# A change to a kernel

A Trainium2 kernel in raw Bass. Each change is traced through the code before it is run; then its result is given, and at the end why.

## The inputs

From the reference program:

~~~python
D_MODEL = 1024
BATCH = 1
SEQ = 512
DEPTH = 1
GRID_W = 64
CTX_LEN = 256
RET_HEADS = 8
RET_QK_DIM = 64
RET_V_DIM = 128
RET_QK_WIDTH = RET_HEADS * RET_QK_DIM
RET_V_WIDTH = RET_HEADS * RET_V_DIM
CHUNK = 128
ROPE_BASE = 10000.0
FOURIER_GROUPS = 4
FOURIER_GROUP_DIM = 128
FOURIER_WIDTH = FOURIER_GROUPS * FOURIER_GROUP_DIM
Q_OFF = 0
K_OFF = Q_OFF + RET_QK_WIDTH
V_OFF = K_OFF + RET_QK_WIDTH
G_OFF = V_OFF + RET_V_WIDTH
F_OFF = G_OFF + RET_V_WIDTH
IN_COLS = F_OFF + FOURIER_WIDTH
N_BRANCHES = 2
FFN_DIM = 2816
CONV_W = 3
N_MOD = 6
EPS = 1e-6
A_GROUPS = 8
A_WIDTH = 1024
A_GROUP_DIM = A_WIDTH // A_GROUPS
N_HEADS = 16
N_KV_HEADS = 4
HEAD_DIM = 64
B_WIDTH = N_HEADS * HEAD_DIM
KV_WIDTH = N_KV_HEADS * HEAD_DIM
WINDOW = 128
BLOCK = 128
N_EXPERTS = 16
CAPACITY_FACTOR = 2
D_EXPERT = 2048
OFF_U = 0
OFF_VA = OFF_U + A_WIDTH
OFF_Q = OFF_VA + A_WIDTH
OFF_K = OFF_Q + B_WIDTH
OFF_VB = OFF_K + KV_WIDTH
OFF_GATE = OFF_VB + KV_WIDTH
_drawn_inputs = setup_inputs
def setup_inputs(seed=0):
    out = dict(first_inputs(seed))
    for name, value in second_inputs(seed + 1).items():
        if name != "x":
            out[name + "_2"] = value
    return out
def setup_inputs(seed=0):
    import zlib
    import numpy as np
    out = dict(_drawn_inputs(seed))
    spreads = {}
    factors = {'b_mod': 4.787,
     'norm1_w': 4.223,
     'b_branch_gate': 8.0,
     'norm2_w': 3.28,
     'conv_b': 8.0,
     'ctx_2': 8.0,
     'c_ctx_2': 6.144,
     'b_ada_2': 5.752,
     'norm1_g_2': 8.0,
     'b_merge_gate_2': 8.0,
     'gmlp_ln_g_2': 8.0,
     'gmlp_ln_b_2': 8.0,
     'b_spatial_2': 8.0,
     'attn_sink_2': 8.0,
     'w_proj_b_2': 3.289,
     'norm2_g_2': 8.0}
    for name, (base, spread) in spreads.items():
        noise = np.random.default_rng([zlib.crc32(name.encode()), seed]).standard_normal(out[name].shape)
        drawn = base * np.exp(spread * noise) if base else spread * noise
        out[name] = __import__('jax').numpy.asarray(drawn.astype(out[name].dtype))
    for name, factor in factors.items():
        out[name] = (out[name] * factor).astype(out[name].dtype)
    return out
~~~

## The kernel

This version passes the check below. Parts that the changes do not touch are left out, as marked.

~~~python
from contextlib import ExitStack
import numpy as np
import concourse.bass as bass
from concourse import mybir
F32 = mybir.dt.float32
F32R = mybir.dt.float32r
ALU = mybir.AluOpType
ACT = mybir.ActivationFunctionType
AX = mybir.AxisListType
P = 128
D = 1024
KT = D // P
L = 512
TT = L // P
# ... lines 15 to 28 left out
NH, NKV, HD = 16, 4, 64
UNITS = NKV * TT
# ... lines 31 to 67 left out
class Banks:
    def __init__(self):
        self.tiles, self.where, self.units = [], {}, []
    def add(self, name, by, width=1):
        if width == 2 and len(self.units) % 2:
            self.units.append(None)
        i = len(self.tiles)
        assert name not in self.where, name
        nth = sum(1 for t in self.tiles if t[1] == by) + 1
        self.tiles.append((name, by, len(self.units), nth, width))
        self.where[name] = i
        self.units += [i] * width
    def skip(self, n):
        self.units += [None] * n
# ... lines 82 to 93 left out
def plan_banks():
    b = Banks()
    def norm(tag):
        b.add(tag, "A")
        b.add((tag, "wide"), "D")
    def merge(tag):
# ... lines 100 to 105 stand in the diff
    for c in range(PE_MODS):
        b.add(("mod1", c), "A")
        b.add(("mod1", "T", c), "D")
        if c in (1, 2):
            b.skip(6)
    for i in range(8):
        if i == 4:
            b.add(("nc", "wide"), "D")
# ... lines 114 to 116 left out
    b.skip(1)
# ... lines 118 to 205 left out
def build_two_blocks(nc, x, c, ctx, w_mod, w_in, ret_decay_f, ret_decay_b, w_ret_out, w_four_out,
# ... lines 207 to 212 left out
    with es:
        def sb(name, *shape):
            return es.enter_context(nc.sbuf_tensor(name, [P, *shape], F32))
# ... lines 216 to 231 left out
        small = sb("small", 160)
        ps = es.enter_context(nc.psum_tensor("ps", [P, 8 * 512], F32))
# ... lines 234 to 236 left out
        ident = const("ident")
        eps_col = small[:, 0:1]
        def at(off, *dims, rounded=False):
            n = int(np.prod(dims))
            assert off + n <= AW, (off, n)
            v = (arena_r if rounded else arena)[:, off:off + n]
            if len(dims) == 2:
                v = v.rearrange("p (a b) -> p a b", a=dims[0])
            if len(dims) == 3:
                v = v.rearrange("p (a b c) -> p a b c", a=dims[0], b=dims[1])
            if len(dims) == 4:
                v = v.rearrange("p (a b c d) -> p a b c d", a=dims[0], b=dims[1], c=dims[2])
            return v
        def slot(i, k):
            return slots[i % SLOTS][:, :].rearrange("p (k n) -> p k n", k=k)
        names = """landed0 landed1 landed2 landed3 landed4 landed5 landed6 landed7 chunk_free tile_full freed_a freed_d consts_in
            vecs_in half_low x_squared_odd ctx_in ctx_t_in first_mods bcast_in dve_chain pool_chain ones_ready silu_ready mods_ready high_ready low_ready
            loads_turn merged_high merged_low branch_high branch_low act_high act_low h_plain
# ... lines 255 to 261 stand in the diff
            yg_ready tok_full tok_squared tok_root tok_recip out_ready rows_in mod_landed0 mod_landed1 mod_landed2""".split()
        S = {n: es.enter_context(nc.semaphore(n)) for n in names}
        FREED = {"A": S["freed_a"], "D": S["freed_d"]}
        def tile(name):
            w = banks.tiles[banks.where[name]][4]
            k = banks.bank(name)
            return ps[:, k * 512:k * 512 + 512 * w]
        filled = []
        def claim(pe, name):
            for by, count in banks.before(name):
                pe.wait_ge(FREED[by], count)
            return tile(name)
        def fill(name, last):
            assert banks.where[name] == len(filled), name
            filled.append(name)
            last.then_inc(S["tile_full"], 1)
        def wait_full(eng, name):
            eng.wait_ge(S["tile_full"], banks.where[name] + 1)
            return tile(name)
        evacuated = {"A": 0, "D": 0}
        def free(name, by, last):
            _, b, _, nth, _ = banks.tiles[banks.where[name]]
            evacuated[by] += 1
            assert b == by and nth == evacuated[by], name
            if last is None:
                nc.vector.sem_inc(FREED[by], 1)
            else:
                last.then_inc(FREED[by], 1)
        def wait_freed(eng, name):
            _, by, _, nth, _ = banks.tiles[banks.where[name]]
            eng.wait_ge(FREED[by], nth)
# ... lines 293 to 495 left out
        q2 = at(4096, KT, L)
# ... lines 497 to 540 left out
        tok_sums = small[:, 48:52]
        decay = small[:, 8:24]
        sink = small[:, 24:40]
        ea = small[:, 64:80]
        lg = small[:, 80:96]
# ... lines 546 to 553 stand in the diff
        @block.sync
        def _(sp):
            sp.dma_start(cst[:, :], consts).then_inc(S["consts_in"], 16)
# ... lines 557 to 562 left out
            for n in [first_in1] + [n for n in range(NCH) if n != first_in1]:
# ... lines 564 to 576 left out
                if order[n] == ("in1", 1):
                    sp.dma_start(ctx_rows, ctx[0].rearrange("(t p) d -> p t d", p=P)).then_inc(S["ctx_in"], 16)
                    sp.dma_start(hc, ctx_t).then_inc(S["ctx_t_in"], 16)
                    for k, v in enumerate((ret_decay_f[0], ret_decay_b[0])):
                        sp.dma_start(small[:, 8 + 8 * k:16 + 8 * k], v.partition_broadcast(P)).then_inc(S["bcast_in"], 16)
                    sp.dma_start(small[:, 24:40], attn_sink_2[0].partition_broadcast(P)).then_inc(S["bcast_in"], 16)
# ... lines 583 to 585 left out
            sp.wait_ge(S["tile_full"], banks.where["m2", "proj", "b", 1, 3] + 1)
# ... lines 587 to 630 left out
        def _(pe):
# ... lines 632 to 708 left out
            def mod_turn(tag, c):
# ... lines 710 to 714 left out
                fill((tag, "T", c), last)
            def mod_step(tag, c):
                w = slot(landed(pe, (tag, c)), KT)
                t = claim(pe, (tag, c))
# ... lines 719 to 722 left out
                fill((tag, c), last)
            def merge(tag):
                ready = 0 if tag == "m1" else FG + KT
                for i, (kind, part, nq) in enumerate(MERGE):
                    name = (tag, kind, part, nq)
                    tiles = [(*name, n) for n in range(4)]
# ... lines 729 to 734 stand in the diff
                        x = (lambda k, a, b, q=p: branch_high(tag, q, k)[:, a:b], lambda k, a, b, v=low: v[:, k, a:b])
                        kt = branches[tag][p][1]
                        if nq == 0:
# ... lines 738 to 741 left out
            def route_bias_tile():
                pe.wait_ge(S["router_in"], 16)
                t = claim(pe, "rbias")
                for k in range(KT):
                    last = pe.matmul(t[:, 0:NE], mod_cols2[:, 24 + k, 0:1].broadcast_to([P, P]), sc_pad[:, k, 0:NE],
                                     start=(k == 0), stop=(k == KT - 1))
                fill("rbias", last)
# ... lines 749 to 947 left out
            def att_scores(i, p):
                kv, n, b0, b1, nb = window(i)
                w = (b1 - b0) * P
                if i:
                    pe.wait_ge(S["exp_done"], 4 * (i - 1) + 2 * p + 2)
# ... lines 953 to 956 left out
                local.then_inc(S["as_half"], 1)
                for j in range(2):
                    for o, c in heads:
# ... lines 960 to 962 left out
                        if j:
                            pe.wait_ge(S["as_half"], 2 * i + p + 1)
# ... lines 965 to 967 left out
                        if k1 == LC:
                            last.then_inc(S["as_full"], 1)
            def att_turn(i, u):
                nb = window(i)[4]
                if u >= nb:
                    return
                pe.wait_ge(S["exp_done"], 4 * i + (4 * u + 3) // nb + 1)
                if u >= 2 and u - 2 < ACT_TURNS:
                    pe.wait_ge(S["at_kept_a"], turns_before(i, "A") + u - 1)
                elif u >= 2:
                    pe.wait_ge(S["at_kept_d"], turns_before(i, "D") + u - 1 - ACT_TURNS)
                elif u == 0 and i:
                    pe.wait_ge(S["at_kept_a"], turns_before(i, "A"))
                    pe.wait_ge(S["at_kept_d"], turns_before(i, "D"))
                if turn_bank(i, u) == 7 and u < 2 and i >= 2:
                    pe.wait_ge(S["pv_free"], i - 1)
                t = ps[:, turn_bank(i, u) * 512:(turn_bank(i, u) + 1) * 512]
                for x in range(4):
                    r, b = divmod(4 * u + x, nb)
                    last = pe.transpose(t[:, x * P:(x + 1) * P],
                                        probs2[(4 * i + r) % 6][:, b * P:(b + 1) * P], ident)
                last.then_inc(S["at_full"], 1)
            def att_values(i):
                kv, n, b0, b1, nb = window(i)
                pe.wait_ge(S["at_kept_a"], turns_before(i + 1, "A"))
                pe.wait_ge(S["at_kept_d"], turns_before(i + 1, "D"))
                if i + 1 < UNITS and turn_bank(i + 1, 3) == 7:
                    pe.wait_ge(S["at_kept_d"], turns_before(i + 1, "D") + 1)
                elif i + 1 < UNITS:
                    pe.wait_ge(S["at_kept_a"], turns_before(i + 2, "A"))
                else:
                    pe.wait_ge(S["pv_free"], i)
                t = ps[:, 7 * 512:8 * 512]
                pt = prob_ts[i % 2][:, 0:4 * nb * P].rearrange("p (a g b q) -> p g b a q", a=2, g=2, b=nb)
# ... lines 1002 to 1019 stand in the diff
            pe.wait_ge(S["kdup_ready"], 1)
            wait_freed(pe, ("vb", 2))
            wait_freed(pe, ("kc2", 0))
            wait_freed(pe, ("vc2", 0))
            for i in range(UNITS + 2):
                if i == UNITS // 2:
                    pe.wait_ge(S["kdup_ready"], 2)
                    wait_freed(pe, ("kc2", 1))
                if i < UNITS:
# ... lines 1029 to 1032 left out
                if i == UNITS:
                    pe.wait_ge(S["exp_done"], 4 * UNITS)
# ... lines 1035 to 1050 left out
            pe.wait_ge(S["pv_free"], UNITS)
# ... lines 1052 to 1234 left out
        def _(act_e):
# ... lines 1236 to 1251 left out
            def token_root(m, sums, n):
                if m:
                    act_e.wait_ge(S["recip_ready"], m)
                A(root[:, 0:n], sums[:, 0:n], ACT.Sqrt, bias=eps_col, scale=1.0 / D).then_inc(S["root_ready"], 1)
# ... lines 1256 to 1263 left out
            def norm_affine(m, dst, width, a, shift, high=None, nth=None, first=None):
                for k in range(KT + 1):
# ... lines 1266 to 1270 left out
                    if k < KT:
                        act_e.wait_ge(S["scaled"], KT * m + k + 1)
                        A(dst[:, k, 0:width], dst[:, k, 0:width], ACT.Identity, bias=shift(k), scale=a(k)).then_inc(
# ... lines 1274 to 1276 left out
            def norm_shift(m, dst, shift, high):
                for k in range(KT):
                    act_e.wait_ge(S["scaled"], KT * m + k + 1)
                    A(high(k, 0, L), dst[:, k, :], ACT.Identity, bias=shift(k)).then_inc(S["h_rounded"], 1)
            def round_h(nth, k, high, src):
                act_e.wait_ge(S["h_plain"], KT * {0: 0, 1: 1, 4: 2}[nth] + k + 1)
                A(high(k, 0, src.shape[2]), src[:, k, :], ACT.Copy).then_inc(S["h_rounded"], 1)
            issued = [0]
            def prepare(name):
                for i in next_splits(issued, name):
                    sl = landed(act_e, order[split[i]])
                    if i >= 2:
                        wait_spent(act_e, split[i - 2])
                    else:
                        i and wait_full(act_e, ("mod1", 2))
                    n = split_words(i)
                    A(slots_r[high_slot(i)][:, 0:n], slots[sl][:, 0:n], ACT.Copy).then_inc(S["high_ready"], 1)
# ... lines 1294 to 1297 left out
            def half_high(kind, i, q):
# ... lines 1299 to 1303 left out
                A(slots_r[high_slot(at_split)][:, c], slots[split[at_split] % RAW][:, c], ACT.Copy).then_inc(
# ... lines 1305 to 1323 left out
            def branch_highs(tag, p, ks):
                for k in ks:
                    A(branch_high(tag, p, k), branch_views[tag][p][:, k, :], ACT.Copy).then_inc(
                        S["branch_high"], 1)
            def merge_gates(tag, vi):
                for i, (kind, part, nq) in enumerate(MERGE):
                    if tag == "m1" and i in (1, 2, 3, 7):
                        mod_load("mod1", 10 if i == 7 else 6 + i)
                    prepare((tag, kind, part, nq))
                    if kind == "gate":
                        first = 8 if (tag == "m1") == (part == "a") else 0
                        for n in range(4):
# ... lines 1336 to 1339 left out
                                    act_e.wait_ge(S["ya_ready"], NG)
                            if i == 3 and n in (1, 2):
                                branch_highs(tag, 0, range(2 * n - 2, 2 * n))
# ... lines 1343 to 1355 stand in the diff
                        for k in range(KT):
                            act_e.wait_ge(S["merged_ready"], (0 if tag == "m1" else KT) + k + 1)
                            A(h_high[:, k, :], merge_views[tag][0][:, k, :], ACT.Copy).then_inc(S["merged_high"], 1)
            act_e.dma_start(cols[:, :, :], vectors).then_inc(S["vecs_in"], 16)
            x_tok = slots[early["x"][0]][:, :].rearrange("p (t d) -> p t d", t=TT)
            x_sums = small[:, 60:64]
            act_e.wait_ge(S["ones_ready"], 4)
            A(small[:, 4:5], eps_col, ACT.Sqrt)
# ... lines 1364 to 1391 left out
            A(ea, decay, ACT.Exp).then_inc(S["decay_exp"], 1)
            act_e.wait_ge(S["decay_ready"], 1)
            for d in range(2):
                for t in range(CT):
                    c0 = CONST["age"][0] + 2 * d + t
                    A(ctxw[:, d, t, :], lg[:, 8 * d:8 * d + 8], ACT.Exp, scale=cst[:, c0:c0 + 1]).then_inc(
# ... lines 1398 to 1406 left out
            def decayed_queries(j):
                if j:
                    act_e.wait_ge(S["qdec_ready"], 2 * j)
                A(half_decay[:, 0, :], tpos, ACT.Exp, scale=qcol[:, 0, j:j + 1]).then_inc(S["table_in"], 1)
                A(half_decay[:, 1, :], tpos, ACT.Exp, scale=qcol[:, 1, j:j + 1],
                  bias=qcol[:, 2, j:j + 1]).then_inc(S["table_in"], 1)
            def decay_table(h):
# ... lines 1414 to 1419 left out
                A(tb[:, c0:c1], tb[:, c0:c1], ACT.Exp).then_inc(S["table_exp"], 1)
            def g_high(q):
# ... lines 1422 to 1427 left out
                A(slots_r[high_slot(g_split)][:, c], slots[split[g_split] % RAW][:, c], ACT.Copy).then_inc(
# ... lines 1429 to 1440 left out
            A(carry[:, 1, :], qcol[:, 1, :], ACT.Exp, scale=-float(HALF)).then_inc(S["decay_exp"], 1)
# ... lines 1442 to 1481 left out
            for g in range(FG):
                A(sine_part[:, g, 1:NYQ], wait_full(act_e, ("z", g))[:, NYQ + 1:L], ACT.Copy).then_inc(
# ... lines 1484 to 1501 left out
            def round_act(k):
                act_e.wait_ge(S["act_ready"], k + 1 if k < FT - 2 else FT)
                A(act_high(k), act[:, k, :], ACT.Copy).then_inc(S["act_high"], 1)
# ... lines 1505 to 1526 left out
            def first_high(q):
# ... lines 1528 to 1531 left out
                A(slots_r[high_slot(first_in2)][:, c], slots[split[first_in2] % RAW][:, c], ACT.Copy).then_inc(
# ... lines 1533 to 1541 left out
            A(final_root, final_root, ACT.Sqrt, bias=eps_col).then_inc(S["final_ready"], 1)
# ... lines 1543 to 1565 left out
            for hh in range(2):
                prepare(("in2", 2 + hh))
                for t in range(TT):
                    copy_out(("va", hh, t), va[:, t, hh * 512:(hh + 1) * 512], ACT.Gelu_apprx_tanh)
                    if hh:
                        act_e.wait_ge(S["ln_stats"], t + 1)
                        A(stats[:, t, 14:15], stats[:, t, 13:14], ACT.Sqrt, bias=eps_col).then_inc(S["ln_root"], 1)
# ... lines 1573 to 1588 left out
            act_e.wait_ge(S["kdup_ready"], 1)
            t = wait_full(act_e, ("kc2", 0))
            for kv in range(2):
                for o in (0, 64):
                    last = A(kcdup[o:o + 64, kv, :], t[64 * kv:64 * kv + 64, 0:LC], ACT.Copy)
            free(("kc2", 0), "A", last)
            copy_out(("vc2", 0), vcx[:, 0, :], width=256)
            def att_exp(i, p):
                kv, n, _, _, nb = window(i)
                act_e.wait_ge(S["nm_ready"], 2 * i + p + 1)
                for g in range(2):
                    r = 2 * p + g
                    c = 3 * 512 * p + g * nb * P
                    j = 4 * i + r
                    if j >= 6:
                        before, rb = divmod(j - 6, 4)
# ... lines 1605 to 1618 stand in the diff
                  ACT.Copy).then_inc(S["at_kept_a"], 1)
            def gate_high(q):
                if q == 0:
# ... lines 1622 to 1625 left out
                last = A(slots_r[high_slot(gate_split)][:, c], slots[split[gate_split] % RAW][:, c], ACT.Copy)
# ... lines 1627 to 1629 left out
            for i in range(UNITS + 1):
                if i:
                    for u in range(ACT_TURNS):
                        att_keep(i - 1, u)
                if i < UNITS:
                    att_exp(i, 0)
# ... lines 1636 to 1644 stand in the diff
                prepare(("out2", nq))
            norm_squares(6, "n4", xT, L, lambda k: wait_freed(act_e, ("out2", k)))
            A(small[:, 5:6], eps_col, ACT.Exp)
# ... lines 1648 to 1651 left out
            A(aff[:, :, :], aff[:, :, :], ACT.Exp).then_inc(S["aff_exp"], 1)
# ... lines 1653 to 1655 left out
            free("affT", "A", A(aff_t[0:NE, :], wait_full(act_e, "affT")[0:NE, :], ACT.Copy))
# ... lines 1657 to 1662 left out
            def keep_gathered(it):
                for d in range(4):
# ... lines 1665 to 1669 left out
                    last = A(xe[:, d, :], ps[:, 6 * 512 + d * P:6 * 512 + (d + 1) * P], ACT.Identity,
                             bias=perm_cols[:, 1, r, j:j + 1], scale=perm_cols[:, 0, r, j:j + 1])
# ... lines 1672 to 1675 left out
            for it in range(PAIRS):
                free_before = LOOP_FREE + it * PAIR_CHUNKS
                if it == PAIRS - 1:
                    for i, dst in enumerate((g2_row, final_row)):
                        act_e.wait_ge(S["rows_full"], i + 1)
                        for hh in range(2):
                            A(dst[:, hh * 512:(hh + 1) * 512], ps[:, (4 + 2 * i + hh) * 512:(5 + 2 * i + hh) * 512],
                              ACT.Copy).then_inc(S["rows_kept"], 1)
                for n in range(FQ):
# ... lines 1685 to 1688 left out
                    A(hmid[:, n * 512:(n + 1) * 512], ps[:, n * 512:(n + 1) * 512], ACT.Silu).then_inc(
                        S["silu_done"], 1)
                for n in range(FQ):
                    act_e.wait_ge(S["hmt_full"], FQ * it + n + 1)
                    A(hmid_t[:, 4 * n:4 * n + 4, :].rearrange("p a b -> p (a b)"),
                      ps[:, (turned_at(it) + n) * 512:(turned_at(it) + n + 1) * 512], ACT.Copy).then_inc(
                          S["hmt_ready"], 1)
                if it + 1 < PAIRS:
                    keep_gathered(it + 1)
                    act_e.wait_ge(S["chunk_free"], free_before + PAIR_CHUNKS)
                    for hh in range(2):
                        A(y_sb[:, hh * 512:(hh + 1) * 512], ps[:, (4 + hh) * 512:(5 + hh) * 512],
                          ACT.Copy).then_inc(S["y_ready"], 1)
            A(small[:, 4:5], eps_col, ACT.Sqrt)
            for t in range(TT):
                act_e.wait_ge(S["tok_full"], 2 * t + 2)
                b = TOKEN_BANKS[t]
                A(squared[:, t, :], ps[:, b * 512:(b + 2) * 512], ACT.Square,
                  accum_out=tok_sums[:, t:t + 1]).then_inc(S["tok_squared"], 1)
                act_e.wait_ge(S["tok_squared"], t + 1)
                A(root[:, t:t + 1], tok_sums[:, t:t + 1], ACT.Sqrt, bias=eps_col, scale=1.0 / D).then_inc(
                    S["tok_root"], 1)
        @block.vector
        def _(ve):
            chained = [0]
            def link(ins):
                chained[0] += 1
                ins.then_inc(S["dve_chain"], 1)
                ve.wait_ge(S["dve_chain"], chained[0])
            def wide(v, *shape):
                return v.broadcast_to(list(shape))
            issued = [0]
            def prepare(name):
                for i in next_splits(issued, name):
                    sl, n = split[i] % RAW, split_words(i)
                    ve.wait_ge(S["high_ready"], i + 1)
                    ve.tensor_tensor(slots_r[sl][:, 0:n], slots[sl][:, 0:n],
                                     slots_r[high_slot(i)][:, 0:n].bitcast(F32), ALU.subtract).then_inc(
                        S["low_ready"], 1)
# ... lines 1728 to 1737 left out
            def low_h(nth, k, high, low, src, shift=None):
                ve.wait_ge(S["h_rounded"], KT * nth + k + 1)
                if shift is not None:
                    ve.scalar_tensor_tensor(low(k, 0, L), src[:, k, :], shift(k), high(k, 0, L).bitcast(F32),
                                            ALU.add, ALU.subtract).then_inc(S["h_ready"], 1)
                    return
                ve.tensor_tensor(low(k, 0, src.shape[2]), src[:, k, :], high(k, 0, src.shape[2]).bitcast(F32),
                                 ALU.subtract).then_inc(S["h_ready"], 1)
            both_rows = [("mod2", c) for c in range(4)]
            def mod_sum(tag, c):
# ... lines 1748 to 1750 left out
                for j in range(4):
                    if (tag, c) in both_rows:
                        ve.wait_ge(S["dve_chain"], chained[0])
                        chained[0] += 1
                        ve.scalar_tensor_tensor(products, w[:, j, :], 1.0, rows[:, 1, :], ALU.mult, ALU.mult,
                                                accum_out=cc[:, 4 * c + j, 1:2]).then_inc(S["dve_chain"], 1)
                    last = ve.scalar_tensor_tensor(w[:, j, :], w[:, j, :], 1.0, rows[:, 0, :], ALU.mult, ALU.mult,
                                                   accum_out=cc[:, 4 * c + j, 0:1])
# ... lines 1759 to 1790 left out
            def norm_recip(m, tag, width):
# ... lines 1792 to 1796 left out
                if m:
                    wait_full(ve, (norm_tags[m - 1], "wide"))
                ve.reciprocal(recip[:, 0:n], root[:, 0:n]).then_inc(S["recip_ready"], 1)
            def norm_scale(m, tag, src, dst, width, weight=None, split_h=None):
                r = wait_full(ve, (tag, "wide"))[:, 0:width]
# ... lines 1802 to 1830 left out
                free(name, "D", ve.tensor_tensor(dst.rearrange("p (h e) -> p h e", e=DV), t,
                                                 wide(negmean[:, 4:8].unsqueeze(2), P, 4, DV), ALU.add))
            def merged_rest(tag, k):
                ve.wait_ge(S["merged_high"], (0 if tag == "m1" else KT) + k + 1)
                ve.tensor_tensor(merged_low[tag][:, k, :], merge_views[tag][0][:, k, :],
                                 h_high[:, k, :].bitcast(F32), ALU.subtract).then_inc(S["merged_low"], 1)
            def branch_rest(tag, p):
                done = (0 if tag == "m1" else FG + KT) + (branches[tag][0][1] if p else 0)
                for k in range(branches[tag][p][1]):
                    ve.wait_ge(S["branch_high"], done + k + 1)
                    ve.tensor_tensor(branch_lows[tag][p][:, k, :], branch_views[tag][p][:, k, :],
                                     branch_high(tag, p, k).bitcast(F32), ALU.subtract).then_inc(
                                         S["branch_low"], 1)
            def merged_tiles(tag):
                for i, (kind, part, nq) in enumerate(MERGE):
                    p = "ab".index(part)
                    prepare((tag, kind, part, nq))
# ... lines 1848 to 1853 stand in the diff
                        branch_rest(tag, 1)
                    for n in range(4 if kind == "proj" else 0):
                        name = (tag, "proj", part, nq, n)
# ... lines 1857 to 1861 left out
                        free(name, "D", ve.tensor_tensor(v, t, v, ALU.mult))
# ... lines 1863 to 1872 left out
                    free(name, "D", ve.scalar_tensor_tensor(xT[:, n, :], t, cc[:, gate + n, 0:1], xT[:, n, :],
                                                            ALU.mult, ALU.add))
            def projected(tag, cc):
                prepare((tag, 0))
                if tag == "out2":
                    ve.wait_ge(S["router_in"], 16)
                    ve.tensor_tensor(sc_pad[:, :, NE:2 * NE], sc_pad[:, :, 0:NE],
                                     wide(scale_a[:, 2, :].unsqueeze(2), P, KT, NE), ALU.mult).then_inc(
# ... lines 1881 to 1892 left out
                free("rbias", "D", ve.tensor_copy(route_bias, wait_full(ve, "rbias")[:, 0:NE]))
# ... lines 1894 to 1898 left out
            for k in range(1, KT, 2):
                if k % 4 == 3:
                    t = k // 2
                    ve.scalar_tensor_tensor(unused[:, t, :], x_tok[:, t, :], 1.0, x_tok[:, t, :], ALU.mult, ALU.mult,
                                            accum_out=small[:, 60 + t:61 + t]).then_inc(S["x_squared_odd"], 1)
                free(("xT", k), "D", ve.tensor_copy(xT[:, k, :], wait_full(ve, ("xT", k))))
# ... lines 1905 to 1946 left out
            for d in range(2):
                for t in range(CT):
                    ve.tensor_tensor(kw[:, d, t, :].rearrange("p (h e) -> p h e", e=DK),
                                     kc[:, t, :].rearrange("p (h e) -> p h e", e=DK),
                                     wide(ctxw[:, d, t, :].unsqueeze(2), P, H1, DK), ALU.mult).then_inc(
# ... lines 1952 to 1964 left out
                        free("S", "D", ve.tensor_copy(state[:, :, :, :].rearrange("p d j e -> p (d j e)"), ss))
# ... lines 1966 to 2015 left out
            for n in range(KT):
                if n == 4:
                    prepare(("in1", 5))
# ... lines 2019 to 2023 left out
            for t in range(2):
                wait_freed(ve, ("f", t))
                b = wait_full(ve, ("f", t + 2))
                last = ve.tensor_tensor(f_tok[:, 2 + t, :], f_tok[:, t, :], b, ALU.subtract)
                if t:
                    last.then_inc(S["f_ready"], 1)
                free(("f", t + 2), "D", ve.tensor_tensor(f_sums[:, t, :], f_tok[:, t, :], b, ALU.add))
            wait_freed(ve, ("f", TT - 1))
# ... lines 2032 to 2039 stand in the diff
                t = wait_full(ve, ("z", g))
                ve.wait_ge(S["sine_kept"], g + 1)
                ve.tensor_copy(z[:, g, 0:NYQ + 1:NYQ], t[:, 0:NYQ + 1:NYQ])
                ve.tensor_tensor(z[:, g, 1:NYQ], t[:, 1:NYQ], sine_part[:, g, 1:NYQ], ALU.add)
                free(("z", g), "D", ve.tensor_tensor(z[:, g, L - 1:NYQ:-1], t[:, 1:NYQ], sine_part[:, g, 1:NYQ],
                                                     ALU.subtract))
# ... lines 2046 to 2054 left out
            def act_rest(k0):
                for k in range(k0, min(k0 + 4, FT)):
                    ve.wait_ge(S["act_high"], k + 1)
                    ve.tensor_tensor(act_low_v[:, k, :], act[:, k, :], act_high(k).bitcast(F32),
                                     ALU.subtract).then_inc(S["act_low"], 1)
# ... lines 2060 to 2155 left out
            for kv in range(NKV):
                for o in (0, 64):
                    last = ve.tensor_copy(kdup[o:o + 64, kv, :],
                                          krot[64 * (kv % 2):64 * (kv % 2) + 64, kv // 2, :])
                if kv % 2:
                    last.then_inc(S["kdup_ready"], 1)
            link(ve.tensor_scalar(nsink, sink, -1.0, None, ALU.mult))
            def att_max(i, p):
                kv, n, _, _, nb = window(i)
                c, h = 3 * 512 * p, 4 * kv + 2 * p
                ve.wait_ge(S["as_full"], 4 * i + 2 * p + 2)
                blocks, ms = slice(masked(n)[0][0], masked(n)[-1][0] + 1, 2), slice(masked(n)[0][1], masked(n)[-1][1] + 1)
                t = ps[:, c:c + 2 * nb * P].rearrange("p (g b s) -> p g b s", g=2, s=P)[:, :, blocks, :]
# ... lines 2169 to 2188 stand in the diff
                ve.wait_ge(S["at_full"], sum(window(x)[4] for x in range(i)) + u + 1)
                ve.tensor_copy(prob_ts[i % 2][:, 512 * u:512 * u + 512],
# ... lines 2191 to 2201 stand in the diff
                c = slice(q * SLOT // 4, (q + 1) * SLOT // 4)
                last = ve.tensor_tensor(slots_r[sl][:, c], slots[sl][:, c],
                                        slots_r[high_slot(gate_split)][:, c].bitcast(F32), ALU.subtract)
                if q == 3:
                    last.then_inc(S["low_ready"], 1)
            def late_context_keys():
                ve.wait_ge(S["kdup_ready"], 2)
                t = wait_full(ve, ("kc2", 1))
                for kv in (2, 3):
                    for o in (0, 64):
                        last = ve.tensor_copy(kcdup[o:o + 64, kv, :], t[64 * (kv % 2):64 * (kv % 2) + 64, 0:LC])
                free(("kc2", 1), "D", last)
            issued[0] = gate_split + 1
# ... lines 2215 to 2222 stand in the diff
                    att_keep(i - 1, 3)
                if i < UNITS:
                    att_max(i, 1)
                if 0 < i <= UNITS:
                    att_keep(i - 1, 4)
                if i >= 2:
# ... lines 2229 to 2234 stand in the diff
            wait_full(ve, ("nc2", "wide"))
            ve.reciprocal(recip[:, 0:TT], root[:, 0:TT]).then_inc(S["recip_ready"], 1)
            ve.wait_ge(S["recip_ready"], 7)
            r = wait_full(ve, "router")[:, 0:TT * NE].rearrange("p (t e) -> p t e", e=NE)
            top = rt_small[:, 0:TT]
            free("router", "D", ve.tensor_tensor(aff, r, wide(recip[:, 0:TT].unsqueeze(2), P, TT, NE), ALU.mult))
            wait_freed(ve, "router")
            link(ve.tensor_tensor(aff, aff, wide(route_bias.unsqueeze(1), P, TT, NE), ALU.add))
            link(ve.tensor_reduce(top, aff, AX.X, ALU.max))
            ve.tensor_tensor(aff, aff, wide(top.unsqueeze(2), P, TT, NE), ALU.subtract).then_inc(
                S["row_ready"], 1)
            ve.wait_ge(S["aff_exp"], 1)
            link(ve.tensor_reduce(rt_small[:, 4:8], aff, AX.X, ALU.add))
            link(ve.reciprocal(rt_small[:, 4:8], rt_small[:, 4:8]))
            ve.tensor_tensor(aff, aff, wide(rt_small[:, 4:8].unsqueeze(2), P, TT, NE), ALU.mult).then_inc(
# ... lines 2250 to 2312 left out
            for it in range(PAIRS):
# ... lines 2314 to 2317 left out
                for n in range(FQ):
# ... lines 2319 to 2323 left out
                    ve.tensor_tensor(hmid[:, n * 512:(n + 1) * 512], hmid[:, n * 512:(n + 1) * 512],
                                     ps[:, (4 + n) * 512:(5 + n) * 512], ALU.mult).then_inc(S["hm_ready"], 1)
# ... lines 2326 to 2333 left out
            for t in range(TT):
                ve.wait_ge(S["tok_root"], t + 1)
                ve.reciprocal(recip[:, t:t + 1], root[:, t:t + 1]).then_inc(S["tok_recip"], 1)
# ... lines 2337 to 2342 left out
        def _(po):
# ... lines 2344 to 2377 left out
            def table_diagonal(h):
                po.wait_ge(S["table_exp"], h + 1)
                tb = tables[h // 2 % 2][h % 2][:, P:2 * P]
                po.tensor_tensor(tb, tb, ident, ALU.add).then_inc(S["table_ready"], 1)
# ... lines 2382 to 2453 left out
def shape_constants():
# ... lines 2455 to 2468 left out
    sel = np.zeros((P, 2), f)
# ... lines 2470 to 2518 left out
    for i, rows, at in ((0, first, V1), (1, dict(w0=conv[0], w1=conv[1]), V2),
                        (2, dict(w2=conv[2], b=w["conv_b"]), V3), (3, second, V4)):
# ... lines 2521 to 2560 left out
~~~

## The check

Each version is built for the chip and then run in the instruction-level simulator with its race detector on. The run must end, and the outputs must be finite and agree with the reference within bounds. A version can fail by a data race, a semaphore race, a deadlock, NaN or inf, wrong values, a read of memory that it has not written, or a refusal by the build. The simulator fills memory that was never written with NaN and refuses most reads of bytes that still belong to an earlier tile. The race detector takes semaphore waits and drains, with what follows from them, as order. Queue order serves between TensorE's matmuls and transposes, except in the row-tile case below; on another engine it does not order a compute instruction's write after an earlier compute instruction's read, whatever the distance. It also counts as data races, when nothing orders them, two engines on one PSUM bank and 32-partition quadrant, reads included; two matmuls from different row tiles of one tiling mode into one bank and quadrant; and two Pool instructions in which different Q7 cores both read or both write the same 16 partitions, the cores being counted from each operand's start partition. A wait on an engine's compute instruction covers its earlier compute instructions. Most reads of SBUF or PSUM bytes last written under another tensor's name are refused, padding included.

## Change 1, to the kernel above

~~~diff
--- before.py
+++ after.py
@@ -100,6 +100,12 @@
         for i, (kind, part, nq) in enumerate(MERGE):
             for n in range(4):
                 b.add((tag, kind, part, nq, n), "A" if kind == "gate" else "D")
+            if (tag, i) == ("m2", 0):
+                b.add("rdenT", "A")
+                b.skip(7)
+            if (tag, i) == ("m2", 1):
+                for k in range(KT):
+                    b.add(("rden", k), "D")
     for k in range(KT):
         b.add(("xT", k), "AD"[k % 2])
     b.add(("n1", "wide"), "D")
@@ -255,7 +261,7 @@
             h_rounded h4_ready sq_ready sum_ready quarter_high final_ready root_ready ctx_squared x_squared g_quarter recip_ready scaled h_ready rope_cos rope_in q_ready kw_ready
             decay_ready qdec_ready dist_in table_in table_arg table_exp table_ready o_square g_ready
             merged_ready pair_in0 pair_in1 pair_in2 pair_in3 up_halves_in conv_mid gelu_ready act_ready ln_ready ln_stats ln_root ya_ready exp_done
-            kdup_ready as_half as_full nm_ready sink_arg sink_exp at_full at_kept_a at_kept_d
+            kdup_ready as_half as_full nm_ready sink_arg sink_exp at_full at_kept_a at_kept_d den_summed rden_high
             r_ready pv_full pv_free row_ready aff_exp router_in router_w aff_ready rank_ready sel_ready wsel_full
             wsel_ready xe_full xe_low xe_high gate_full up_full silu_done hm_ready hmt_full hmt_ready y_ready sc_full x_added
             f_ready sine_kept stored decay_exp stage2_in mod_summed half_free xe_first xe_first_kept aff_read chosen_ready rank_masked last0 last1 last2 last3 late0 late1 late2 rows_full rows_kept
@@ -546,8 +552,11 @@
         qcol = small[:, 96:108].rearrange("p (a b) -> p a b", a=3)
         ctxw = small[:, 112:144].rearrange("p (d t h) -> p d t h", d=2, t=CT)
         nsink = small[:, 64:80]
-        neg_m, den, sink_e, rden, sink_t = (small[:, 80 + 8 * j:88 + 8 * j].rearrange("p (b r) -> p b r", b=2)
-                                            for j in range(5))
+        unit_rows, unit_rows_r = at(17920, TT, 2 * NH), at(17920, TT, 2 * NH, rounded=True)
+        den, neg_m = unit_rows[:, :, 0:NH], unit_rows[:, :, NH:2 * NH]
+        rden_low, rden_high = unit_rows_r[:, :, 0:NH], unit_rows_r[:, :, NH:2 * NH]
+        head_sel = at(18048, NH, rounded=True)
+        rden_t = at(16384, L, rounded=True)
         tops = small[:, 120:124].rearrange("p (b g) -> p b g", b=2)
         negmean = at(17536, 8)
         block = es.enter_context(nc.Block())
@@ -729,6 +738,10 @@
                     if kind == "gate":
                         done = 3 if (tag, i) == ("m2", 0) else 0
                         feature_tiles(name, tiles[done:], h_parts, c0=done * P)
+                        if (tag, i) == ("m2", 0):
+                            turn_reciprocals()
+                        if (tag, i) == ("m2", 1):
+                            spread_reciprocals()
                     else:
                         p = "ab".index(part)
                         low = branch_lows[tag][p]
@@ -1002,18 +1015,23 @@
                 for b in range(nb):
                     vals = vb[:, b0 + b, :] if b < b1 - b0 else vcx[:, b - (b1 - b0), :]
                     for g in range(2):
-                        pe.matmul(t[64 * g:64 * g + 64, 0:256].rearrange("p (a q) -> p a q", a=2),
-                                  vals[:, kv * HD:(kv + 1) * HD], pt[:, g, b, :, :],
-                                  start=(b == 0), stop=(b == nb - 1))
-                pe.wait_ge(S["r_ready"], i + 1)
-                for a in range(2):
-                    for g in range(2):
-                        r = 2 * a + g
-                        last = pe.matmul(t[64 * g:64 * g + 64, 256 + a * P:256 + (a + 1) * P],
-                                         rden[:, i % 2, r:r + 1].broadcast_to([P, 64]), ident,
-                                         start=True, stop=True)
-                        if a == 1:
+                        last = pe.matmul(t[64 * g:64 * g + 64, 0:256].rearrange("p (a q) -> p a q", a=2),
+                                         vals[:, kv * HD:(kv + 1) * HD], pt[:, g, b, :, :],
+                                         start=(b == 0), stop=(b == nb - 1))
+                        if b == nb - 1:
                             last.then_inc(S["pv_full"], 1)
+            def turn_reciprocals():
+                pe.wait_ge(S["r_ready"], 1)
+                t = claim(pe, "rdenT")
+                for n in range(TT):
+                    last = pe.transpose(t[0:2 * NH, n * P:(n + 1) * P], unit_rows[:, n, :], ident)
+                fill("rdenT", last)
+            def spread_reciprocals():
+                wait_freed(pe, "rdenT")
+                for k in range(KT):
+                    sel = head_sel[0:2 * NH, 2 * k:2 * k + 2].unsqueeze(2).broadcast_to([2 * NH, 2, 64])
+                    fill(("rden", k), pe.matmul(claim(pe, ("rden", k)), sel, rden_t[0:2 * NH, :],
+                                                start=True, stop=True))
             def first_gate(n):
                 name = ("m2", *MERGE[0])
                 feature_tiles(name, [(*name, n)], h_parts, c0=n * P)
@@ -1343,13 +1361,15 @@
                             col = V1["b_gate"] + first + 4 * nq + n
                             copy_out((tag, "gate", part, nq, n), merge_views[tag]["ab".index(part)][:, 4 * nq + n, :],
                                      ACT.Sigmoid, bias=cols[:, vi, col:col + 1])
+                    if (tag, i) == ("m2", 0):
+                        free("rdenT", "A", A(rden_t[0:2 * NH, :], wait_full(act_e, "rdenT")[0:2 * NH, :], ACT.Copy))
                     if i == 3:
                         branch_highs(tag, 0, range(4, branches[tag][0][1]))
                     if i == 4:
                         if tag == "m1":
                             act_e.wait_ge(S["g_ready"], KT)
                         else:
-                            act_e.wait_ge(S["pv_free"], UNITS)
+                            wait_freed(act_e, ("rden", KT - 1))
                         branch_highs(tag, 1, range(branches[tag][1][1]))
                     if i == 7:
                         wait_full(act_e, (tag, "proj", "a", 1, 3))
@@ -1605,14 +1625,14 @@
                         nbb = window(before)[4]
                         upto = (rb * nbb + nbb - 1) // 4 + 1
                         act_e.wait_ge(S["at_full"], sum(window(x)[4] for x in range(before)) + upto)
-                    if i >= 2:
-                        act_e.wait_ge(S["r_ready"], i - 1)
+                    h = 4 * kv + r
                     A(probs2[j % 6][:, 0:nb * P], ps[:, c:c + nb * P], ACT.Exp,
-                      bias=neg_m[:, i % 2, r:r + 1], accum_out=den[:, i % 2, r:r + 1]).then_inc(S["exp_done"], 1)
-            def att_sink(i):
-                act_e.wait_ge(S["sink_arg"], i + 1)
-                act_e.wait_ge(S["exp_done"], 4 * i + 4)
-                A(sink_e[:, i % 2, :], sink_t[:, i % 2, :], ACT.Exp).then_inc(S["sink_exp"], 1)
+                      bias=neg_m[:, n, h:h + 1], accum_out=den[:, n, h:h + 1]).then_inc(S["exp_done"], 1)
+            def att_sinks():
+                act_e.wait_ge(S["sink_arg"], 1)
+                A(neg_m, neg_m, ACT.Exp).then_inc(S["sink_exp"], 1)
+                act_e.wait_ge(S["den_summed"], 1)
+                A(rden_high, den, ACT.Copy).then_inc(S["rden_high"], 1)
             def att_keep(i, u):
                 act_e.wait_ge(S["at_full"], sum(window(x)[4] for x in range(i)) + u + 1)
                 A(prob_ts[i % 2][:, 512 * u:512 * u + 512], ps[:, turn_bank(i, u) * 512:(turn_bank(i, u) + 1) * 512],
@@ -1636,9 +1656,9 @@
                     if i == 0:
                         copy_out(("vc2", 1), vcx[:, 1, :], width=256)
                     att_exp(i, 1)
-                    att_sink(i)
                 if 2 <= i < 6:
                     gate_high(i - 2)
+            att_sinks()
             act_e.wait_ge(S["pv_full"], 2 * UNITS)
             merge_gates("m2", 3)
             for nq in range(2):
@@ -1848,6 +1868,8 @@
                     if tag == "m1" and i < 4:
                         mod_sum("mod1", 6 + i)
                         mod_columns("mod1", 6 + i)
+                    if (tag, i) == ("m2", 2):
+                        scale_values()
                     if i == 3:
                         branch_rest(tag, 0)
                     if i == 4:
@@ -2032,8 +2054,8 @@
             ve.tensor_tensor(f_tok[:, 0, :], f_sums[:, 0, :], f_sums[:, 1, :], ALU.add)
             ve.tensor_tensor(f_tok[:, 1, :], f_sums[:, 0, :], f_sums[:, 1, :], ALU.subtract).then_inc(
                 S["f_ready"], 1)
+            prepare(("in1", 6))
             mod_sum("mod1", 5)
-            prepare(("in1", 6))
             mod_columns("mod1", 4)
             mod_columns("mod1", 5)
             for g in range(FG):
@@ -2169,20 +2191,24 @@
                 link(ve.tensor_tensor(t, t, wide(mask[:, ms, :].unsqueeze(1), P, 2, len(masked(n)), P), ALU.add))
                 link(ve.tensor_reduce(tops[:, p, :],
                                       ps[:, c:c + 2 * nb * P].rearrange("p (g s) -> p g s", g=2), AX.X, ALU.max))
-                if i >= 2:
-                    ve.wait_ge(S["sink_exp"], i - 1)
-                ve.scalar_tensor_tensor(neg_m[:, i % 2, 2 * p:2 * p + 2], tops[:, p, :], -1.0, nsink[:, h:h + 2],
+                ve.scalar_tensor_tensor(neg_m[:, n, h:h + 2], tops[:, p, :], -1.0, nsink[:, h:h + 2],
                                         ALU.mult, ALU.min).then_inc(S["nm_ready"], 1)
-                if p:
-                    ve.wait_ge(S["nm_ready"], 2 * i + 2)
-                    ve.tensor_tensor(sink_t[:, i % 2, :], neg_m[:, i % 2, :], sink[:, 4 * kv:4 * kv + 4],
-                                     ALU.add).then_inc(S["sink_arg"], 1)
-            def att_recip(i):
-                ve.wait_ge(S["sink_exp"], i + 1)
-                if i >= 2:
-                    ve.wait_ge(S["pv_full"], 2 * (i - 1))
-                link(ve.tensor_tensor(rden[:, i % 2, :], den[:, i % 2, :], sink_e[:, i % 2, :], ALU.add))
-                ve.reciprocal(rden[:, i % 2, :], rden[:, i % 2, :]).then_inc(S["r_ready"], 1)
+            def att_recips():
+                ve.wait_ge(S["nm_ready"], 2 * UNITS)
+                ve.wait_ge(S["exp_done"], 4 * UNITS)
+                ve.tensor_tensor(neg_m, neg_m, wide(sink.unsqueeze(1), P, TT, NH), ALU.add).then_inc(
+                    S["sink_arg"], 1)
+                ve.tensor_tensor(head_sel[0:2 * NH, :], ident[0:2 * NH, 0:NH], ident[0:2 * NH, NH:2 * NH], ALU.add)
+                ve.wait_ge(S["sink_exp"], 1)
+                link(ve.tensor_tensor(den, den, neg_m, ALU.add))
+                ve.reciprocal(den, den).then_inc(S["den_summed"], 1)
+                ve.wait_ge(S["rden_high"], 1)
+                ve.tensor_tensor(rden_low, den, rden_high.bitcast(F32), ALU.subtract).then_inc(S["r_ready"], 1)
+            def scale_values():
+                ve.wait_ge(S["pv_free"], UNITS)
+                for k in range(KT):
+                    t = wait_full(ve, ("rden", k))
+                    free(("rden", k), "D", ve.tensor_tensor(q2[:, k, :], t, q2[:, k, :], ALU.mult))
             def att_keep(i, u):
                 if u >= window(i)[4]:
                     return
@@ -2191,11 +2217,10 @@
                                ps[:, turn_bank(i, u) * 512:(turn_bank(i, u) + 1) * 512]).then_inc(S["at_kept_d"], 1)
             def att_out(i):
                 kv, n = window(i)[:2]
-                t = ps[:, 7 * 512:8 * 512].rearrange("p (m a q) -> p m a q", m=2, a=2)
-                v = q2[:, 2 * kv:2 * kv + 2, n * P:(n + 1) * P]
                 ve.wait_ge(S["pv_full"], 2 * (i + 1))
-                link(ve.tensor_copy(v, t[:, 0, :, :]))
-                ve.tensor_tensor(v, v, t[:, 1, :, :], ALU.mult).then_inc(S["pv_free"], 1)
+                ve.tensor_copy(q2[:, 2 * kv:2 * kv + 2, n * P:(n + 1) * P],
+                               ps[:, 7 * 512:7 * 512 + 256].rearrange("p (a q) -> p a q", a=2)).then_inc(
+                    S["pv_free"], 1)
             def gate_low(q):
                 sl = split[gate_split] % RAW
                 ve.wait_ge(S["high_ready"], gate_split + 1)
@@ -2215,8 +2240,6 @@
             for i in range(UNITS + 2):
                 if i == 1:
                     late_context_keys()
-                if 0 < i <= UNITS:
-                    att_recip(i - 1)
                 if i < UNITS:
                     att_max(i, 0)
                 if 0 < i <= UNITS:
@@ -2229,6 +2252,7 @@
                     att_out(i - 2)
                 if 6 <= i < 10:
                     gate_low(i - 6)
+            att_recips()
             merged_tiles("m2")
             projected("out2", mod_cols2)
             wait_freed(ve, "n4")
~~~

### Trace

1. The diff, hunk by hunk.
- `plan_banks`: adds tile `rdenT` ("A") and `skip(7)` after m2 group 0, and eight `("rden", k)` ("D") after group 1.
- New semaphores `den_summed`, `rden_high`.
- `neg_m`, `den` move from `small` to `unit_rows` = arena 17920..18047, shape [P, 4, 32]. `rden_low`, `rden_high` are the rounded view of the same words. `head_sel` = 18048..18063 and `rden_t` = 16384..16895, both rounded.
- PE `merge`: calls `turn_reciprocals` (i=0) and `spread_reciprocals` (i=1).
- PE `att_values`: broadcast matmuls and the `r_ready` wait go; `pv_full` moves to the last value matmuls. Two new functions.
- ACT `merge_gates`: copies `rdenT` out; at i=4 waits on `("rden", 7)` freed instead of `pv_free`.
- ACT `att_exp` indexes by (n, h); `att_sinks` runs once.
- DVE: `scale_values` at m2 i=2; `prepare(("in1", 6))` moves before `mod_sum("mod1", 5)`.
- DVE `att_max`, `att_recips`, `att_out` (now one copy); the per-unit `att_recip` goes.

2. Fill and free order against the plan. PE fills gate group 0, `rdenT`, group 1, rden 0..7, which is the plan's order. ACT frees `rdenT` after group 0's four tiles. `MERGE` is left out; ACT calls `branch_highs(tag, 0, ...)` at i=3, so groups 0..3 read as gates. The "D" order is then rden 0..7 before the proj tiles, and DVE calls `scale_values` at i=2. `rdenT` plus `skip(7)` is 8 units, the rden tiles 8 more, so later bank numbers keep their value mod 8. The builder's asserts hold.

3. Semaphore counts, UNITS = 16. `pv_full`: two increments per unit (g=0,1 at b=nb-1); `att_out(i)` waits 2(i+1), last 32. `nm_ready` reaches 32 and `exp_done` 64, both equal to the waits in `att_recips`. `sink_arg`, `sink_exp`, `den_summed`, `rden_high`, `r_ready` each get one increment and a wait for 1.

4. Can the tail deadlock? The chain is DVE `sink_arg`, ACT `sink_exp`, DVE `den_summed`, ACT `rden_high`, DVE `r_ready`, PE transposes. ACT's `att_sinks` follows its loop. DVE reaches `att_recips` after `att_out(15)`, which needs `pv_full` 32, hence ACT's `att_keep(15, u)`, issued in ACT's trip i=16, before `att_sinks`. In the merge, PE claims rden k after group 1; rden 4..7 land on group 1's banks, freed by ACT at i=1. DVE's `prepare` for i=0..2 precedes `scale_values` and needs ACT's `prepare` at i=2, whose `wait_spent(split[i-2])` body is left out. Chunks spent by groups 0 and 1 precede the spread, so no cycle shows in the printed lines.

5. Removed waits. ACT's `r_ready` i-1, DVE's `sink_exp` i-1 and `pv_full` 2(i-1) guarded the i%2 slots. Now each (n, h) is written once: unit (kv, n) writes columns 4kv..4kv+3 of row n. Those guards are no longer needed. Bank 7 reuse: `att_values(i)` waits on `at_kept_d` for `att_keep(i+1, 3)` or on `pv_free`; DVE's `att_out(i-1)` sits in trip i+1 and `att_keep(i+1, 3)` in trip i+2, so the copy is covered. The other branch goes through `att_turn`'s `pv_free` wait, unchanged.

6. In-place chain on `unit_rows`. DVE `neg_m += sink` waits `nm_ready` 32 (own writes) and `exp_done` 64 (ACT's bias reads). ACT Exp in place waits `sink_arg`. `den + neg_m` waits `sink_exp` and is linked before the reciprocal. ACT writes `rden_high` over `neg_m` words after `den_summed`, which covers the earlier DVE read. DVE writes `rden_low` over `den` in place after `rden_high`; ACT's read of `den` is that same instruction. Every hop has its wait.

7. `head_sel`. Written by DVE without its own increment. The later DVE instruction raises `r_ready`, which covers it, and PE waits `r_ready` before `turn_reciprocals`, ahead of the spread. Both inputs start at partition 0, one quadrant. Row p<16 gets a 1 at column p; row 16+j gets a 1 at column j. So the spread adds low and high for each head. Chunk k=2kv+a, half g holds head 4kv+2a+g = 2k+g, and `sel` takes columns 2k, 2k+1. The arithmetic is right.

8. Under which name are the bytes written and read? `at` picks `arena_r if rounded else arena`: two tensors over the same words. After `att_sinks` and `att_recips`, the last writers are `A(rden_high, den, ACT.Copy)` for columns 16..31 and `ve.tensor_tensor(rden_low, ...)` for columns 0..15, both through `unit_rows_r`, that is `arena_r`. The next reader is `pe.transpose(t[0:2 * NH, n * P:(n + 1) * P], unit_rows[:, n, :], ident)`, with `unit_rows = at(17920, TT, 2 * NH)`, that is `arena`. At n=0 it reads words 17920..17951, all last written as `arena_r`. The check refuses most reads of bytes last written under another tensor's name. The printed code reads rounded data back with `.bitcast(F32)` on the rounded view (`rden_high.bitcast(F32)`, `slots_r[...].bitcast(F32)`); the transpose does not. The declaration of `arena_r` is left out: if it is a bitcast view of `arena`, the name is shared and this read is accepted. `low_ready` writes `slots_r[sl]` over `slots[sl]` and the visible readers of `slots` follow fresh loads, so nothing printed shows a plain-name read after a rounded write. The suspicion stays open and leads to a refused read.

9. Operand legality. `sel` is the stationary operand, [32, 2, 64], column steps 1 and 0, rounded dtype, with `rden_t` [32, 512] rounded as moving; output 128 partitions by 512 fp32, one bank. The Trainium skill does not say whether a three-dimensional stationary pattern is accepted. The transpose gives [32, 128] fp32 at partition 0, four pieces in one bank, none accumulating. `scale_values` has one PSUM input.

10. Row tiles and PSUM. The K=32 spread matmuls each write their own bank from row tile 0, and each bank is claimed. `scale_values` waits `tile_full` per tile and `pv_free` 16 for its own earlier `q2` copies. ACT reads `q2` at i=4 after rden 7 is freed. Ordered.

11. Arena overlap. Other tenants of 16384..16895 and 17920..18063 are in lines left out; a clash with a live attention or merge buffer cannot be tested. The moved `prepare(("in1", 6))` waits `high_ready`; whether ACT's side depends on `mod_sum("mod1", 5)` is also left out.

12. Weighing. Counts, order and values close. The open item that the printed lines show is step 8: the first transpose in `turn_reciprocals` reads through `arena` words last written through `arena_r`, on every schedule. It depends on the two being separately named tensors, which the two names suggest. A build refusal of `sel` would come earlier but has no rule behind it; an arena clash is only possible. The forecast is a refused read at that transpose.

Verdict before the run: it reads memory that it has not written, or goes out of bounds (chance of passing: 42 in 100).

### Result

The version was refused by the build.

~~~text
AssertionError: matmul: the stationary operand (lhsT) lowers to [[18432, 32], [1, 2], [0, 64]], which must be a [K, M] pattern with exactly one free dimension (got 3 dims including the partition dim); slice or rearrange lhsT so its free dims merge (the compiler back end: "RHS AP can only have one free dimension")
  line 639, in build_two_blocks: @block.tensor
  line 1070, in _: merge("m2")
  line 744, in merge: spread_reciprocals()
  line 1033, in spread_reciprocals: fill(("rden", k), pe.matmul(claim(pe, ("rden", k)), sel, rden_t[0:2 * NH, :],
~~~

## Trying a fix

The build refuses the `lhsT` of the matmul in `spread_reciprocals`: `[[18432, 32], [1, 2], [0, 64]]` is 32 partitions, then two free dims, where the stationary operand may have one. Change 1 builds it with `head_sel[0:2 * NH, 2 * k:2 * k + 2].unsqueeze(2).broadcast_to([2 * NH, 2, 64])`. Step 1 advances to the next head column and step 0 repeats it 64 times; no single step gives both, so the dims cannot merge. A repair can give each head's 64 output partitions their own one-free-dim operand. The removed code did so, with a `[P, 64]` broadcast column into `t[64 * g:64 * g + 64, ...]`. A widened selector in memory would need 1024 arena words that the printed lines do not show as free. The Trainium skill's PSUM page says float32r matmuls force the full column group, so the half-width matmuls read both operands as fp32, like the removed ones. The other printed stationary operands have one free dim.

~~~diff
--- before.py
+++ after.py
@@ -1029,8 +1029,14 @@
             def spread_reciprocals():
                 wait_freed(pe, "rdenT")
+                sel = head_sel.bitcast(F32)
+                turned = rden_t.bitcast(F32)
                 for k in range(KT):
-                    sel = head_sel[0:2 * NH, 2 * k:2 * k + 2].unsqueeze(2).broadcast_to([2 * NH, 2, 64])
-                    fill(("rden", k), pe.matmul(claim(pe, ("rden", k)), sel, rden_t[0:2 * NH, :],
-                                                start=True, stop=True))
+                    t = claim(pe, ("rden", k))
+                    for g in range(2):
+                        h = 2 * k + g
+                        last = pe.matmul(t[64 * g:64 * g + 64, :],
+                                         sel[0:2 * NH, h:h + 1].broadcast_to([2 * NH, 64]), turned[0:2 * NH, :],
+                                         start=True, stop=True)
+                    fill(("rden", k), last)
             def first_gate(n):
                 name = ("m2", *MERGE[0])
~~~

Each stationary operand becomes 32 partitions by one free dim of 64 at step 0, so the refusal goes. The two matmuls of a tile share row tile 0 and write different quadrants of one bank; the second carries the single `tile_full` increment, so all counts stay. The new risk is an fp32 matmul with K=32 at column 64. Behind it remain the `arena`/`arena_r` read of step 8, and arena tenants in left-out lines. Passing is somewhat likelier than not. Chance of passing: 67 in 100.

The patched version passed the check.

The run confirms that one free dim per stationary operand cures the refusal, and that the step 8 read is accepted; the patched version was not run on a chip. It does not show that the fp32 view was needed, since float32r at column 64 was never tried. The patch gives up the rounded, full-width spread: 16 fp32 matmuls replace 8, and the high and low split, made for rounded operands, is still computed and still summed by the selector. No other printed place needs mending.

## Why change 1 failed

The rule that decides the case comes from the message: a stationary operand, `perf_mode=DoubleRow` apart, is a [K, M] pattern with exactly one free dimension. Outside `perf_mode=DoubleRow`, two free dims are acceptable only if they merge into one [step, count] pair, and a step-0 inner dim under a step-1 outer dim, both with counts above 1, cannot.

Before the change these lines were protected by their form. Each broadcast repeated a single column, `rden[:, i % 2, r:r + 1].broadcast_to([P, 64])`, and `mod_cols2[:, 24 + k, 0:1].broadcast_to([P, P])` still does.

On a chip. The build refuses this version, so no program exists and nothing reaches a chip.

The trace in hindsight. Step 9 saw the operand, "[32, 2, 64], column steps 1 and 0", left open whether such a pattern is accepted, and moved on. Step 12 then ranked it low because it "has no rule behind it", taking a missing rule as acceptance. The printed stationary broadcasts that had passed repeat one column, and a build refusal precedes any simulated read.

Step 8's fault is not real. It took this read for a refused one, although the check is said to refuse only most such reads. The patched version keeps `pe.transpose(..., unit_rows[:, n, :], ident)` after the writes through `unit_rows_r`, and the check accepts it.

To carry over. When a change builds a matmul's stationary operand (outside `perf_mode=DoubleRow`) from a view, for instance with `unsqueeze` and `broadcast_to`, write out its [step, count] pairs and check that the free dims merge into exactly one; a step-0 dim under a step-1 dim, both with counts above 1, does not, and the build refuses it.
